# A change to a kernel

A Trainium2 kernel in raw Bass for eight cores. Each change is traced through the code before it is run; then its result is given, and at the end why.

## The inputs

From the reference program:

~~~python
D_MODEL = 1024
BATCH = 16
SEQ = 2048
DEPTH = 1
MLA_HEADS = 8
MLA_Q_RANK = 384
MLA_KV_RANK = 256
MLA_NOPE = 64
MLA_ROPE = 32
MLA_V = 64
MLA_WIDTH = MLA_HEADS * MLA_V
ROPE_THETA = 10000.0
Q_BLOCK = 128
GLA_HEADS = 4
GLA_HEAD_K = 64
GLA_HEAD_V = 128
GLA_DK = GLA_HEADS * GLA_HEAD_K
GLA_DV = GLA_HEADS * GLA_HEAD_V
GLA_GATE_RANK = 16
GLA_GATE_NORMALIZER = 16.0
GLA_CHUNK = 64
PLE_DIM = 256
EPS = 1e-6
IN_SPLITS = (
    MLA_Q_RANK,
    MLA_KV_RANK,
    MLA_ROPE,
    MLA_WIDTH,
    GLA_DK,
    GLA_DK,
    GLA_DV,
    GLA_GATE_RANK,
    GLA_DV,
    D_MODEL,
    D_MODEL,
)
IN_WIDTH = sum(IN_SPLITS)
def setup_inputs(seed: int = 0) -> dict:
    key = jax.random.key(seed)
    ks = jax.random.split(key, 24)
    f32 = jnp.float32
    def w(k, shape, fan_in):
        return jax.random.normal(k, shape, f32) * (fan_in ** -0.5)
    def gain(k, shape):
        return 1.0 + 0.02 * jax.random.normal(k, shape, f32)
    x = jax.random.normal(ks[0], (BATCH, SEQ, D_MODEL), f32)
    p = jax.random.normal(ks[1], (DEPTH, BATCH, SEQ, PLE_DIM), f32)
    offs = jax.random.randint(ks[2], (BATCH, 1), 0, 4096, dtype=jnp.int32)
    positions = offs + jnp.arange(SEQ, dtype=jnp.int32)[None, :]
    return {
        'x': x,
        'p': p,
        'positions': positions,
        'norm_in_g': gain(ks[3], (DEPTH, D_MODEL)),
        'w_in': w(ks[4], (DEPTH, D_MODEL, IN_WIDTH), D_MODEL),
        'q_norm_g': gain(ks[5], (DEPTH, MLA_Q_RANK)),
        'w_uq': w(ks[6], (DEPTH, MLA_Q_RANK, MLA_HEADS * (MLA_NOPE + MLA_ROPE)), MLA_Q_RANK),
        'kv_norm_g': gain(ks[7], (DEPTH, MLA_KV_RANK)),
        'w_ukv': w(ks[8], (DEPTH, MLA_KV_RANK, MLA_HEADS * (MLA_NOPE + MLA_V)), MLA_KV_RANK),
        'w_gk_up': w(ks[9], (DEPTH, GLA_GATE_RANK, GLA_DK), GLA_GATE_RANK),
        'b_gk': 0.1 * jax.random.normal(ks[10], (DEPTH, GLA_DK), f32),
        'gla_norm_g': gain(ks[11], (DEPTH, GLA_HEAD_V)),
        'w_mla_br': w(ks[12], (DEPTH, MLA_WIDTH, D_MODEL), MLA_WIDTH),
        'w_gla_br': w(ks[13], (DEPTH, GLA_DV, D_MODEL), GLA_DV),
        'w_out': w(ks[14], (DEPTH, D_MODEL, D_MODEL), D_MODEL),
        'w_ple': w(ks[15], (DEPTH, PLE_DIM, D_MODEL), PLE_DIM),
        'ple_norm_g': gain(ks[16], (DEPTH, D_MODEL)),
        'ple_gate_norm_g': gain(ks[17], (DEPTH, D_MODEL)),
        'w_ple_gate': w(ks[18], (DEPTH, D_MODEL, D_MODEL), D_MODEL),
        'final_norm_g': gain(ks[19], (D_MODEL,)),
    }
~~~

## The kernel

This version passes the check below. Parts that the changes do not touch are left out, as marked.

~~~python
import contextlib
import numpy as np
import concourse.bass as bass
import concourse.mybir as mybir
from concourse.bass_utils import run_bass_kernel_spmd
F32 = mybir.dt.float32
BF16 = mybir.dt.bfloat16
I32 = mybir.dt.int32
AF = mybir.ActivationFunctionType
ALU = mybir.AluOpType
NCORES = 8
SEQ = 2048
D = 1024
# ... lines 14 to 16 left out
class Signal:
    def __init__(self, sem, known):
        self.sem, self.known, self.values, self.total = sem, known, {}, 0
    def mark(self, *key, by=1):
        self.total += by
        self.values[key] = self.total
        return self.sem, by
    def at(self, *key):
        return self.sem, self.known[key] if self.known is not None else 1
def _program(known):
    nc = bass.Bass("TRN2", target_bir_lowering=False)
    def din(name, shape, dt=F32):
        return nc.dram_tensor(name, list(shape), dt, kind="ExternalInput").ap()
    x = din("x", [2 * SEQ, D])
    pin = din("p", [2 * SEQ, 256])
    pos = din("pos", [1, 2 * SEQ], I32)
    w_in = din("w_in", [D, 4784])
    w_kr = din("w_kr", [D, 48])
# ... lines 35 to 38 left out
    w_mla = din("w_mla", [512, D])
    w_gla = din("w_gla", [512, D])
    w_out = din("w_out", [D, D])
    w_ple = din("w_ple", [256, D])
    w_pg = din("w_pg", [D, D])
    g_in = din("g_in", [1, D])
    g_gla = din("g_gla", [1, 128])
    g_ple = din("g_ple", [1, D])
    g_pg = din("g_pg", [1, D])
    g_fin = din("g_fin", [1, D])
    gcols = din("gcols", [128, 8])
    consts = din("consts", [128, C_END])
    out = nc.dram_tensor("out", [2 * SEQ, D], F32, kind="ExternalOutput").ap()
    hu = nc.dram_tensor("hu", [8, 128, 16, 512], BF16, kind="Internal").ap()
# ... lines 53 to 55 left out
    def signal(name):
        if name not in signals:
            sem = top.enter_context(nc.semaphore("s_" + name))
            signals[name] = Signal(sem, None if known is None else known[0][name])
        return signals[name]
# ... lines 61 to 67 left out
    with top:
        uid = [0]
        def sb(stack, name, shape, dt):
            uid[0] += 1
            return stack.enter_context(nc.sbuf_tensor("%s_%d" % (name, uid[0]), list(shape), dt))
        cst = sb(top, "cst", [128, C_END], F32)
        gc = sb(top, "gc", [128, 8], F32)
        ident = sb(top, "ident", [128, 128], BF16)
# ... lines 76 to 88 left out
        with nc.Block() as block:
            @block.sync
            def _(sp):
                sp.dma_start(out=cst[:], in_=consts).then_inc(*cst_in.mark(0, by=16))
                sp.dma_start(out=gc[:], in_=gcols).then_inc(*gc_in.mark(0, by=16))
                sp.wait_ge(*cst_in.at(0))
                sp.wait_ge(*gc_in.at(0))
            @block.vector
            def _(dve):
                dve.wait_ge(*cst_in.at(0))
                dve.tensor_copy(out=ident[:], in_=cst[:, C_ID:C_ID + 128]).then_inc(*const_ready.mark("ident"))
# ... lines 100 to 108 left out
                act.wait_ge(*cst_in.at(0))
                act.wait_ge(*gc_in.at(0))
            @block.gpsimd
            def _(pool):
# ... lines 113 to 120 stand in the diff
            def cost(u):
                return size(u) * (0.25 if u[0] == "T" else 1.0)
            TOTAL = sum(cost(u) for u in UNITS)
            def nk(b):
# ... lines 125 to 149 left out
            with contextlib.ExitStack() as st_:
                wM = sb(st_, "wM", [128, 8, 1152], BF16)
                wkr = sb(st_, "wkr", [128, 8, 48], BF16)
                wuq = sb(st_, "wuq", [128, 3, 768], BF16)
                wkk = sb(st_, "wkk", [128, 2, 512], BF16)
                wkv = sb(st_, "wkv", [128, 2, 512], BF16)
# ... lines 156 to 163 stand in the diff
                sq = sb(st_, "sq", [128, 4, 512], BF16)
                rq = sb(st_, "rq", [128, 512], F32)
                cqn = sb(st_, "cqn", [128, 3, 512], BF16)
                ckvn = sb(st_, "ckvn", [128, 2, 512], BF16)
                sg = [sb(st_, "sg%d" % i, [128, 4, 512], BF16) for i in range(2)]
                posi = sb(st_, "posi", [128, 512], I32)
                cs = sb(st_, "cs", [128, 2, 512], F32)
                kr = sb(st_, "kr", [48, 512], BF16)
                qr = sb(st_, "qr", [128, 2, 512], BF16)
                pT = [sb(st_, "pT%d" % i, [128, 2, 512], BF16) for i in range(3)]
# ... lines 174 to 183 stand in the diff
                powc_set, ms_eps = signal("M_powc_set"), signal("M_ms_eps")
                sumsq, rstd, normed = signal("M_sumsq"), signal("M_rstd"), signal("M_normed")
                turned, hT_full = signal("M_turned"), signal("M_hT_full")
                ang, trig = signal("M_ang"), signal("M_trig")
                proj_ps, proj_cp, low_sq = signal("M_proj_ps"), signal("M_proj_cp"), signal("M_low_sq")
                low_ln, low_rs, low_n, gate = signal("M_low_ln"), signal("M_low_rs"), signal("M_low_n"), signal("M_gate")
                kr_mul, kr_rot, q_mul, q_rot = signal("M_kr_mul"), signal("M_kr_rot"), signal("M_q_mul"), signal("M_q_rot")
# ... lines 191 to 199 stand in the diff
                def low_slot(u):
                    return {"L": u[1], "K": (3 + u[1]) % 4, "G": (1 + u[1]) % 4}[u[0]]
                def free_slot(b, u):
                    if u[0] == "L" or u == ("K", 0):
# ... lines 204 to 207 left out
                with nc.Block() as block:
                    @block.tensor
                    def _(pe):
# ... lines 211 to 222 left out
                        def project(b, u, w, col, width):
                            o = take((b, u), (kr_mul.at(b, 3) if u[0] == "R" else proj_cp.at(b, *u)))
# ... lines 225 to 229 left out
                        def unit(b, u):
                            kind, c = u
                            if kind == "T":
                                pe.wait_ge(*normed.at(b, c))
# ... lines 234 to 240 stand in the diff
                            elif kind in ("L", "K"):
                                if kind == "L" and c == 0:
                                    pe.wait_ge(*hT_full.at(b, 3))
                                    if b == 0:
                                        pe.wait_ge(*w_at["wMa"].at(0))
                                yield from project(b, u, wM, (0 if kind == "L" else 384) + c * 128, 128)
                            elif kind == "G":
# ... lines 248 to 250 left out
                            elif kind == "R":
# ... lines 252 to 254 left out
                            elif kind == "S":
                                o = take((b, u), low_ln.at(b, c))
                                n = 2 if c else 3
                                for k in range(n):
                                    pe.wait_ge(*low_sq.at(b, "K" if c else "L", k))
                                    ins = pe.matmul(ps[o][:], lhsT=ones_bf[:], rhs=sq[:, (3 + k) % 4 if c else k, :], start=k == 0, stop=k == n - 1)
                                    if k == n - 1:
# ... lines 262 to 268 stand in the diff
                                col = 128 * c + (512 if kind == "X" else 0)
                                for k in range(3):
                                    ins = pe.matmul(ps[o][:], lhsT=wuq[:, k, col:col + 128], rhs=cqn[:, k, :], start=k == 0, stop=k == 2)
                                    if k == 2:
                                        ins.then_inc(*proj_ps.mark(b, *u))
                                    yield 1.0
                            else:
                                if b == 0 and c == 0:
                                    pe.wait_ge(*w_at["wkk" if kind == "N" else "wkv"].at(0))
                                pe.wait_ge(*low_n.at(b, 1, 1))
                                o = take((b, u), proj_cp.at(b, *u))
                                cols = slice(c * 128, (c + 1) * 128)
                                for k in range(2):
                                    if kind == "N":
# ... lines 283 to 296 left out
                        def scores(f):
                            b, i, j = flat[f]
                            c0 = col0(b, j)
                            T = key_tile(b, j)
# ... lines 301 to 306 stand in the diff
                                hold(o, prob.at(f))
                                ins = pe.matmul(ps[o][:, c0:512], lhsT=kT[0:96, 2 * i + hh, T * 128:(T + 1) * 128], rhs=qT[b % 2][0:96, 2 * i + hh, c0:512],
                                                start=True, stop=True)
                            ins.then_inc(*score.mark(f))
                        def outputs(f):
# ... lines 312 to 317 stand in the diff
                            for hh in range(2):
                                if j == 0:
                                    hold(4 + hh, den_ln.at(b, i, hh), o_cp.at(b, i, hh))
                                ins = pe.matmul(ps[4 + hh][:, c0:512], lhsT=V[:, T, i, hh:hh + 2, :].rearrange("p a d -> p (a d)"), rhs=pT[f % 3][:, hh, c0:512],
# ... lines 322 to 332 left out
                                next(fill, None)
                        outputs(len(flat) - 2)
                        outputs(len(flat) - 1)
                        drain_pass(pe, "M")
# ... lines 337 to 361 stand in the diff
                                for r in range(2):
# ... lines 363 to 375 stand in the diff
                            for u in UNITS:
                                after(b, u)
                        drain_pass(sp, "M")
# ... lines 379 to 400 stand in the diff
                                pool.wait_ge(*q_mul.at(b, 3))
                                pool.tensor_tensor(out=qr[:, 0, :], in0=low[:, 0, :], in1=low[:, 1, :], op=ALU.subtract).then_inc(*q_rot.mark(b, 0))
                                pool.tensor_tensor(out=qr[:, 1, :], in0=low[:, 2, :], in1=low[:, 3, :], op=ALU.add).then_inc(*q_rot.mark(b, 1))
                        def pair_end(b, i):
# ... lines 405 to 410 left out
                            pool.tensor_tensor(out=ua[:, i, :], in0=oc[:], in1=dn[:], op=ALU.mult).then_inc(*ua_done.mark(b, i))
                            pool.wait_ge(*ua_done.at(b, i))
                            pool.dma_start(out=hu[b, :, 8 + i, :], in_=ua[:, i, :]).then_inc(*u_out[i].mark(b, by=16))
                        pool.dma_start(out=wM[:, :, 0:640], in_=wi[:, :, 0:640]).then_inc(*w_at["wMa"].mark(0, by=16))
# ... lines 415 to 422 stand in the diff
                        pool.dma_start(out=wkk[:], in_=kchunks(w_ukvk)).then_inc(*w_at["wkk"].mark(0, by=16))
# ... lines 424 to 431 stand in the diff
                                if i and j == 2:
                                    pair_end(b, i - 1)
                                if b and (i, j) == (0, 2):
                                    pair_end(b - 1, 3)
# ... lines 436 to 459 stand in the diff
                                if u == ("K", 1):
                                    act.wait_ge(*proj_ps.at(b, "S", 0))
                                elif b:
                                    act.wait_ge(*proj_ps.at(b - 1, "S", 1))
                                act.activation(out=sq[:, n, :], in_=low[:, n, :], func=AF.Square).then_inc(*low_sq.mark(b, *u))
                            elif kind == "S":
# ... lines 466 to 468 left out
                                elif b:
                                    act.wait_ge(*low_n.at(b - 1, 1, 1))
                                act.activation(out=rq[:], in_=ps[bank[b, u]][:], func=AF.Ln, scale=1.0 / (256 if c else 384), bias=EPS).then_inc(*low_ln.mark(b, c))
                                act.wait_ge(*low_ln.at(b, c))
                                act.activation(out=rq[:], in_=rq[:], func=AF.Exp, scale=-0.5).then_inc(*low_rs.mark(b, c))
                            elif u == ("G", 3):
# ... lines 475 to 477 left out
                                act.activation(out=cs[:], in_=cs[:], func=AF.Sin, scale=TWO_PI).then_inc(*trig.mark(b))
                                act.wait_ge(*proj_cp.at(b, "G", 3))
# ... lines 480 to 482 left out
                        def pair_end(b, i):
# ... lines 484 to 489 left out
                            act.activation(out=dn[:], in_=dn[:], func=AF.Exp, scale=-1.0).then_inc(*den_rc.mark(b, i))
                        def weights(f):
                            b, i, j = flat[f]
                            c0 = col0(b, j)
                            act.wait_ge(*score.at(f))
                            if f >= 3:
# ... lines 496 to 507 stand in the diff
                                weights(at_step[b, i, j])
                                if i and j == 1:
                                    pair_end(b, i - 1)
                                if b and (i, j) == (0, 1):
                                    pair_end(b - 1, 3)
# ... lines 513 to 521 stand in the diff
                    def _(dve):
                        def norm(b, t):
# ... lines 524 to 530 stand in the diff
                            dve.wait_ge(*pos_in.at(b))
                            if b:
                                dve.wait_ge(*q_rot.at(b - 1, 1))
                            dve.tensor_scalar(out=rev, in0=posi[:], scalar1=freq, scalar2=None, op0=ALU.mult).then_inc(*ang.mark(b, 0))
                            whole = low[:, 1:3, :].bitcast(I32)
                            dve.tensor_scalar(out=whole[:, 0, :], in0=posi[:], scalar1=freq, scalar2=0.25, op0=ALU.mult, op1=ALU.add).then_inc(*ang.mark(b, 1))
                            dve.tensor_scalar(out=whole[:, 1, :], in0=posi[:], scalar1=freq, scalar2=None, op0=ALU.mult).then_inc(*ang.mark(b, 2))
                            dve.wait_ge(*ang.at(b, 1))
                            dve.scalar_tensor_tensor(out=cs[:, 0, :], in0=rev, scalar=0.25, in1=whole[:, 0, :], op0=ALU.add, op1=ALU.subtract).then_inc(*ang.mark(b, 3))
# ... lines 540 to 542 left out
                        def after(b, u):
                            kind, c = u
                            if kind == "T":
                                tp = ps[bank[b, u]].bitcast(BF16)
                                dve.wait_ge(*turned.at(b, c))
# ... lines 548 to 556 stand in the diff
                            if kind in ("L", "K", "G"):
                                if free_slot(b, u):
                                    dve.wait_ge(*free_slot(b, u))
                                dve.tensor_copy(out=low[:, low_slot(u), :], in_=ps[bank[b, u]][:]).then_inc(*proj_cp.mark(b, *u))
                            elif kind == "S":
# ... lines 562 to 568 left out
                            elif kind == "R":
# ... lines 570 to 576 left out
                            elif kind == "X":
                                dve.wait_ge(*kr_rot.at(b, 1))
                                for r, n in enumerate((2, 1) if c else (0, 3)):
                                    dve.tensor_tensor(out=low[:, n, :], in0=ps[bank[b, u]][:], in1=cs[:, r, :], op=ALU.mult).then_inc(*q_mul.mark(b, 2 * c + r))
                            elif kind == "V":
                                dve.tensor_copy(out=V[:, slot(b, c), :, 0:3:2, :],
                                                in_=ps[bank[b, u]].rearrange("p (i two d) -> p i two d", two=2, d=64)).then_inc(*proj_cp.mark(b, *u))
                            else:
# ... lines 585 to 590 stand in the diff
                                dve.wait_ge(*ua_done.at(*pair_before(b, i)))
                            dve.tensor_copy(out=oc[0:64, :], in_=ps[4][0:64, :]).then_inc(*o_cp.mark(b, i, 0))
                            dve.tensor_copy(out=oc[64:128, :], in_=ps[5][64:128, :]).then_inc(*o_cp.mark(b, i, 1))
                        def mask(f):
                            b, i, j = flat[f]
                            if j >= 4 * (b % 4):
                                c0 = col0(b, j)
                                dve.wait_ge(*prob.at(f))
# ... lines 599 to 610 stand in the diff
                                mask(at_step[b, i, j])
                                if i and j == 1:
                                    pair_end(b, i - 1)
                                if b and (i, j) == (0, 1):
                                    pair_end(b - 1, 3)
# ... lines 616 to 624 stand in the diff
        def pass_G(s, weights, pre):
            wG, wgl, wg17, ggla_bc = weights
            wP, wo, wpg, wml, wgl_, wpl = pre
            with contextlib.ExitStack() as st_:
# ... lines 629 to 636 left out
                sp_ = sb(st_, "sp", [128, 256], F32)
# ... lines 638 to 648 left out
                st = sb(st_, "stG", [128, 40], F32)
# ... lines 650 to 665 left out
                def before(g, t, back=1):
                    n = 4 * g + t - back
                    return (n // 4, n % 4) if n >= 0 else None
                with nc.Block() as block:
                    @block.tensor
                    def _(pe):
# ... lines 672 to 732 left out
                        def turn_o(g, t):
                            pe.wait_ge(*o_n.at(s, g, t, 3))
                            hold(0, ub_done.at(s, g, t))
                            for h in range(4):
                                hs_ = slice(h * 128, (h + 1) * 128)
                                ins = pe.transpose(out=tpv[:, hs_], in_=onsb[:, hs_], identity=ident[:])
# ... lines 739 to 763 left out
                        drain_pass(pe, ("G", s))
                    @block.sync
                    def _(sp):
                        def load(g):
                            if g >= 2:
                                sp.wait_ge(*kg_ps.at(s, g - 2, 3))
                            sp.dma_start(out=hTs[g % 2][:], in_=hu[4 * s + g, :, 0:8, :]).then_inc(*h_in[g % 2].mark(s, g, by=16))
                        if s == 0:
                            sp.dma_start(out=ggla_bc[:], in_=g_gla.partition_broadcast(128)).then_inc(*w_at["ggla"].mark(0, by=16))
                        load(0)
                        for g in range(4):
                            if g + 1 < 4:
                                load(g + 1)
                            sp.wait_ge(*ub_done.at(s, g, 3))
                            sp.dma_start(out=hu[4 * s + g, :, 12:16, :], in_=ubT[g % 2][:]).then_inc(*u_out[g % 2].mark(s, g, by=16))
                        drain_pass(sp, ("G", s))
                    @block.gpsimd
                    def _(pool):
                        if s == 0:
                            pool.dma_start(out=wG[:, :, 0:1024], in_=wi[:, :, 1184:2208]).then_inc(*w_at["wGa"].mark(0, by=16))
                            pool.dma_start(out=wG[:, :, 1024:1536], in_=wi[:, :, 2224:2736]).then_inc(*w_at["wGb"].mark(0, by=16))
                            pool.dma_start(out=wgl[:], in_=wi[:, :, 2208:2224]).then_inc(*w_at["wgl"].mark(0, by=16))
                            pool.dma_start(out=wg17[0:17, :], in_=w_gk17).then_inc(*w_at["wg17"].mark(0, by=16))
                            pool.dma_start(out=wP[:], in_=wi[:, :, 2736:4784]).then_inc(*w_at["wP"].mark(0, by=16))
                            pool.dma_start(out=wo[:], in_=kchunks(w_out)).then_inc(*w_at["wo"].mark(0, by=16))
                            pool.dma_start(out=wpg[:], in_=kchunks(w_pg)).then_inc(*w_at["wpg"].mark(0, by=16))
                            pool.dma_start(out=wml[:], in_=kchunks(w_mla)).then_inc(*w_at["wml"].mark(0, by=16))
                            pool.dma_start(out=wgl_[:], in_=kchunks(w_gla)).then_inc(*w_at["wgl_"].mark(0, by=16))
                            pool.dma_start(out=wpl[:], in_=kchunks(w_ple)).then_inc(*w_at["wpl"].mark(0, by=16))
                        drain_pass(pool, ("G", s))
                    @block.scalar
                    def _(act):
                        def form(g, t):
# ... lines 797 to 803 left out
                            act.activation(out=etmp[:], in_=ps[4][:, 256:512], func=AF.Exp, scale=-1.0).then_inc(*e_neg.mark(s, g, t))
# ... lines 805 to 815 left out
                            act.activation(out=enbT[r0_], in_=bt, func=AF.Exp, scale=-1.0).then_inc(*enb.mark(s, g, t))
# ... lines 817 to 822 left out
                        def norm_o(g, t):
                            act.wait_ge(*o_ps.at(s, g, t))
                            for h in range(4):
                                if h:
                                    act.wait_ge(*o_sq.at(s, g, t, h - 1))
                                elif before(g, t):
                                    act.wait_ge(*o_ln.at(s, *before(g, t)))
                                act.activation(out=junk2[:], in_=ps[7][:, h * 128:(h + 1) * 128], func=AF.Square,
                                               accum_out=st[:, 24 + h:25 + h]).then_inc(*o_sq.mark(s, g, t, h))
                            act.wait_ge(*o_sq.at(s, g, t, 3))
                            act.activation(out=st[:, 28:32], in_=st[:, 24:28], func=AF.Ln, scale=1.0 / 128, bias=EPS).then_inc(*o_ln.mark(s, g, t))
# ... lines 834 to 836 left out
                            act.activation(out=st[:, 32:36], in_=st[:, 28:32], func=AF.Exp, scale=-0.5).then_inc(*o_rs.mark(s, g, t))
# ... lines 838 to 855 left out
                        drain_pass(act, ("G", s))
                    @block.vector
                    def _(dve):
# ... lines 859 to 878 left out
                        def state(g, t):
# ... lines 880 to 885 left out
                            for h in range(4):
                                dve.scalar_tensor_tensor(out=Sf[r0_, h, :], in0=Sf[r0_, h, :], scalar=ebT[r0_, h, 127:128],
                                                         in1=ps[1][0:64, h * 128:(h + 1) * 128], op0=ALU.mult,
                                                         op1=ALU.add).then_inc(*s_new.mark(s, g, t, h))
                        def norm_o(g, t):
# ... lines 891 to 896 left out
                            for h in range(4):
                                hs_ = slice(h * 128, (h + 1) * 128)
                                dve.scalar_tensor_tensor(out=onsb[:, hs_], in0=ps[7][:, hs_], scalar=st[:, 32 + h:33 + h], in1=ggla_bc[:],
# ... lines 900 to 927 left out
                        drain_pass(dve, ("G", s))
                end_pass(("G", s))
        def pass_P(pre):
            wP, wo, wpg, wml, wgl_, wpl = pre
            with contextlib.ExitStack() as st_:
                gpg_bc = sb(st_, "gpg_bc", [128, D], F32)
                gple_bc = sb(st_, "gple_bc", [128, D], F32)
                gfin_bc = sb(st_, "gfin_bc", [128, D], F32)
                NX = 4
                xt = [sb(st_, "xtP%d" % i, [128, D], F32) for i in range(NX)]
# ... lines 938 to 941 left out
                junk = sb(st_, "junkP", [128, D], BF16)
                x1n = sb(st_, "x1n", [128, D], BF16)
# ... lines 944 to 946 left out
                sig = sb(st_, "sig", [128, D], F32)
                et = sb(st_, "et", [128, D], F32)
                st = sb(st_, "stP", [128, 16], F32)
                powc = sb(st_, "powc", [128, 2], F32)
                g_at = {n: signal("P_in_" + n) for n in ("gpg", "gple", "gfin")}
                hu_in = [signal("P_hu_in%d" % i) for i in range(2)]
                x_in = [signal("P_x_in%d" % i) for i in range(NX)]
# ... lines 954 to 963 left out
                powc_set, ms_eps = signal("P_powc_set"), signal("P_ms_eps")
# ... lines 965 to 970 left out
                with nc.Block() as block:
                    @block.tensor
                    def _(pe):
# ... lines 974 to 1000 left out
                        def turn_p(n):
                            pe.wait_ge(*p_in[n % 2].at(n))
                            hold(0, pT_full.at(n))
                            for c in range(2):
                                ins = pe.transpose(out=tpv[:, c * 128:(c + 1) * 128], in_=pbf[n % 2][:, c * 128:(c + 1) * 128], identity=ident[:])
# ... lines 1006 to 1018 left out
                        def turn_x1(n):
                            pe.wait_ge(*x1_n.at(n))
                            hold(0, x1T_full.at(n))
                            for c in range(8):
                                ins = pe.transpose(out=tpv[:, c * 128:(c + 1) * 128], in_=x1n[:, c * 128:(c + 1) * 128], identity=ident[:])
# ... lines 1024 to 1063 left out
                    def _(sp):
                        def load(n):
                            if n >= NX:
                                sp.wait_ge(*o_out[n % NX].at(n - NX))
                            sp.dma_start(out=xt[n % NX][:], in_=x[128 * n:128 * n + 128, :]).then_inc(*x_in[n % NX].mark(n, by=16))
                        def load_hu(g):
                            if g >= 2:
                                sp.wait_ge(*y_ps.at(g - 2, 7, 1))
                            sp.dma_start(out=hus[g % 2][:], in_=hu[g]).then_inc(*hu_in[g % 2].mark(g, by=16))
                        load_hu(0)
                        for n, dst, src in (("gpg", gpg_bc, g_pg), ("gple", gple_bc, g_ple), ("gfin", gfin_bc, g_fin)):
                            sp.dma_start(out=dst[:], in_=src.partition_broadcast(128)).then_inc(*g_at[n].mark(0, by=16))
                        load_hu(1)
                        for n in range(2):
                            load(n)
                        for n in range(NT):
                            if n + 2 < NT:
                                load(n + 2)
                            if n % 4 == 0 and n // 4 + 2 < 8:
                                load_hu(n // 4 + 2)
                            sp.wait_ge(*o_done.at(n))
                            sp.dma_start(out=out[128 * n:128 * n + 128, :], in_=xt[n % NX][:]).then_inc(*o_out[n % NX].mark(n, by=16))
                        drain_pass(sp, "P")
                    @block.gpsimd
                    def _(pool):
                        def load_p(n):
                            if n >= 2:
                                pool.wait_ge(*p_turn.at(n - 2))
                            pool.dma_start(out=pbf[n % 2][:], in_=pin[128 * n:128 * n + 128, :]).then_inc(*p_in[n % 2].mark(n, by=16))
                        def join(g, m):
# ... lines 1094 to 1096 left out
                            pool.tensor_tensor(out=mgs[g % 2][:, m, :], in0=tt[0][m % 2][:], in1=tt[1][m % 2][:], op=ALU.add).then_inc(*merged.mark(g, m))
                        def rsqrt(col, squared, used, done, n):
# ... lines 1099 to 1101 left out
                            pool.tensor_tensor(out=st[:, col + 2:col + 3], in0=st[:, col:col + 1], in1=powc[:, 0:1], op=ALU.add).then_inc(*ms_eps.mark(col, n))
                            pool.wait_ge(*ms_eps.at(col, n))
                            pool.tensor_tensor(out=st[:, col + 1:col + 2], in0=st[:, col + 2:col + 3], in1=powc[:, 1:2], op=ALU.pow).then_inc(*done.mark(n))
                        load_p(0)
                        load_p(1)
                        pool.memset(powc[:, 0:1], EPS).then_inc(*powc_set.mark(0))
                        pool.memset(powc[:, 1:2], -0.5).then_inc(*powc_set.mark(1))
# ... lines 1109 to 1127 left out
                    def _(act):
# ... lines 1129 to 1140 left out
                        def x1_stats(n):
# ... lines 1142 to 1145 left out
                            act.activation(out=junk[:], in_=xt[n % NX][:], func=AF.Square, scale=1.0 / 32, accum_out=st[:, 0:1]).then_inc(*x1_sq.mark(n))
                        def e_stats(n):
# ... lines 1148 to 1151 left out
                            act.activation(out=junk[:], in_=bank_pair(e_bank(n)), func=AF.Square, scale=1.0 / 32, accum_out=st[:, 4:5]).then_inc(*e_sq.mark(n))
# ... lines 1153 to 1162 left out
                        def x2_stats(n):
# ... lines 1164 to 1167 left out
                            act.activation(out=junk[:], in_=xt[n % NX][:], func=AF.Square, scale=1.0 / 32, accum_out=st[:, 8:9]).then_inc(*x2_sq.mark(n))
# ... lines 1169 to 1192 left out
                    def _(dve):
# ... lines 1194 to 1207 left out
                        def residual(n):
                            dve.wait_ge(*out_ps.at(n))
                            dve.wait_ge(*x_in[n % NX].at(n))
                            dve.tensor_tensor(out=xt[n % NX][:], in0=xt[n % NX][:], in1=bank_pair(4), op=ALU.add).then_inc(*x1_done.mark(n))
                        def x1_norm(n):
# ... lines 1213 to 1217 left out
                            dve.scalar_tensor_tensor(out=x1n[:], in0=xt[n % NX][:], scalar=st[:, 1:2], in1=gpg_bc[:],
                                                     op0=ALU.mult, op1=ALU.mult).then_inc(*x1_n.mark(n))
                        def embed(n):
# ... lines 1221 to 1225 left out
                            dve.scalar_tensor_tensor(out=et[:], in0=bank_pair(e_bank(n)), scalar=st[:, 5:6], in1=gple_bc[:],
                                                     op0=ALU.mult, op1=ALU.mult).then_inc(*e_n.mark(n))
                        def gate_embed(n):
# ... lines 1229 to 1233 left out
                            dve.tensor_tensor(out=xt[n % NX][:], in0=xt[n % NX][:], in1=et[:], op=ALU.add).then_inc(*x2_done.mark(n))
                        def final(n):
# ... lines 1236 to 1238 left out
                            dve.scalar_tensor_tensor(out=xt[n % NX][:], in0=xt[n % NX][:], scalar=st[:, 9:10], in1=gfin_bc[:],
# ... lines 1240 to 1266 left out
        with contextlib.ExitStack() as wp_:
            pre = tuple(sb(wp_, n, sh, BF16) for n, sh in (
                ("wP", [128, 8, 2048]), ("wo", [128, 8, D]), ("wpg", [128, 8, D]), ("wml", [128, 4, D]), ("wglb", [128, 4, D]), ("wpl", [128, 2, D])))
# ... lines 1270 to 1293 left out
def _prep_shared(inp):
    f = lambda a: np.ascontiguousarray(np.asarray(a, dtype=np.float32))
    w_in = f(inp["w_in"][0])
    w_kr = np.zeros((D, 48), np.float32)
# ... lines 1298 to 1307 left out
    gcols[:, 0:3] = f(inp["q_norm_g"][0]).reshape(3, 128).T
    gcols[:, 3:5] = f(inp["kv_norm_g"][0]).reshape(2, 128).T
    return {
# ... lines 1311 to 1313 left out
        "g_in": f(inp["norm_in_g"][0]).reshape(1, D), "g_gla": f(inp["gla_norm_g"][0]).reshape(1, 128),
        "g_ple": f(inp["ple_norm_g"][0]).reshape(1, D), "g_pg": f(inp["ple_gate_norm_g"][0]).reshape(1, D),
        "g_fin": f(inp["final_norm_g"]).reshape(1, D), "gcols": gcols, "consts": _consts(),
    }
def kernel(**inputs):
# ... lines 1319 to 1326 left out
    for c in range(NCORES):
        m = dict(shared)
        m["x"] = np.ascontiguousarray(x[2 * c:2 * c + 2].reshape(2 * SEQ, D))
# ... lines 1330 to 1333 left out
    outs = [np.asarray(r["out"]).reshape(2, SEQ, D) for r in res.results]
    return np.concatenate(outs, axis=0).astype(np.float32)
~~~

## The check

Each version is built for the chip and then run in the instruction-level simulator with its race detector on. The run must end, and the outputs must be finite and agree with the reference within bounds. A version can fail by a data race, a semaphore race, a deadlock, NaN or inf, wrong values, a read of memory that it has not written, or a refusal by the build. The simulator fills memory that was never written with NaN and refuses most reads of bytes that still belong to an earlier tile.

## Change 1, to the kernel above

~~~diff
--- before.py
+++ after.py
@@ -113,8 +113,8 @@
                 pool.wait_ge(*const_ready.at("ones"))
         def pass_M():
             UNITS = ([("T", t) for t in range(4)] + [("L", c) for c in range(3)] + [("K", 0), ("S", 0), ("K", 1), ("G", 0), ("S", 1)]
-                     + [("G", c) for c in range(1, 4)] + [("R", 0), ("X", 0), ("X", 1)] + [("N", i) for i in range(4)]
-                     + [("V", t) for t in range(4)] + [("Q", i) for i in range(4)])
+                     + [("G", c) for c in range(1, 4)] + [("Q", i) for i in range(4)] + [("R", 0), ("X", 0), ("X", 1)]
+                     + [("N", i) for i in range(4)] + [("V", t) for t in range(4)])
             PIECES = {"T": 8, "L": 8, "K": 8, "S": 3, "G": 8, "R": 8, "X": 3, "N": 2, "V": 2, "Q": 3}
             def size(u):
                 return 2 if u == ("S", 1) else PIECES[u[0]]
@@ -156,8 +156,8 @@
                 gin_bc = sb(st_, "gin_bc", [128, D], F32)
                 kT = sb(st_, "kT", [128, 8, 2560], BF16)
                 V = sb(st_, "V", [128, 20, 4, 3, 64], BF16)
-                xt = [sb(st_, "xt%d" % i, [128, D], F32) for i in range(2)]
-                hn = [sb(st_, "hn%d" % i, [128, D], BF16) for i in range(2)]
+                xt = [sb(st_, "xt%d" % i, [128, D], F32) for i in range(4)]
+                hn = [sb(st_, "hn%d" % i, [128, D], BF16) for i in range(4)]
                 hT = sb(st_, "hT", [128, 8, 512], BF16)
                 qT = [sb(st_, "qT%d" % i, [128, 8, 512], BF16) for i in range(2)]
                 low = sb(st_, "low", [128, 4, 512], F32)
@@ -174,10 +174,10 @@
                 oc = sb(st_, "oc", [128, 512], F32)
                 dn = sb(st_, "dn", [128, 512], F32)
                 ua = sb(st_, "ua", [128, 4, 512], BF16)
-                st = sb(st_, "stM", [128, 8], F32)
+                st = sb(st_, "stM", [128, 12], F32)
                 powc = sb(st_, "powcM", [128, 2], F32)
                 w_at = {n: signal("M_in_" + n) for n in ("wMa", "wMb", "wkr", "wuq", "wkk", "wkv", "gin")}
-                x_in = [signal("M_x_in%d" % i) for i in range(2)]
+                x_in = [signal("M_x_in%d" % i) for i in range(4)]
                 pos_in, h_out = signal("M_pos_in"), signal("M_h_out")
                 k_rope, q_rope = signal("M_k_rope"), signal("M_q_rope")
                 u_out = [signal("M_u_out%d" % i) for i in range(4)]
@@ -191,9 +191,6 @@
                 v_ones, score, prob, masked, pv = signal("M_v_ones"), signal("M_score"), signal("M_prob"), signal("M_masked"), signal("M_pv")
                 den_ln, den_rc, o_cp, den_sg, ua_done = signal("M_den_ln"), signal("M_den_rc"), signal("M_o_cp"), signal("M_den_sg"), signal("M_ua_done")
                 bank = {}
-                def x_before(b, t, back):
-                    n = 4 * b + t - back
-                    return (n // 4, n % 4) if n >= 0 else None
                 def pair_before(b, i):
                     n = 4 * b + i - 1
                     return (n // 4, n % 4) if n >= 0 else None
@@ -234,7 +231,7 @@
                                 o = take((b, u), hT_full.at(b, c))
                                 tp = ps[o].bitcast(BF16)
                                 for k in range(8):
-                                    ins = pe.transpose(out=tp[:, k * 128:(k + 1) * 128], in_=hn[c % 2][:, k * 128:(k + 1) * 128], identity=ident[:])
+                                    ins = pe.transpose(out=tp[:, k * 128:(k + 1) * 128], in_=hn[c][:, k * 128:(k + 1) * 128], identity=ident[:])
                                     if k == 7:
                                         ins.then_inc(*turned.mark(b, c))
                                     yield 0.25
@@ -262,7 +259,7 @@
                                         ins.then_inc(*proj_ps.mark(b, *u))
                                     yield 1.0
                             elif kind in ("X", "Q"):
-                                if b == 0 and u == ("X", 0):
+                                if b == 0 and u == ("Q", 0):
                                     pe.wait_ge(*w_at["wuq"].at(0))
                                 pe.wait_ge(*low_n.at(b, 0, 2))
                                 o = take((b, u), q_mul.at(b, 2 * c + 1) if kind == "X" else proj_cp.at(b, *u))
@@ -301,6 +298,8 @@
                             if i == 0 and j == 0:
                                 pe.wait_ge(*proj_cp.at(b, "Q", 3))
                                 pe.wait_ge(*q_rope.at(b))
+                            if i == 0 and j == 4 * (b % 4):
+                                pe.wait_ge(*proj_cp.at(b, "N", 3))
                                 pe.wait_ge(*k_rope.at(b))
                             for hh in range(2):
                                 o = 2 * (f % 2) + hh
@@ -312,6 +311,8 @@
                             b, i, j = flat[f]
                             c0 = col0(b, j)
                             T = key_tile(b, j)
+                            if i == 0 and j == 4 * (b % 4):
+                                pe.wait_ge(*proj_cp.at(b, "V", 3))
                             pe.wait_ge(*(masked.at(f) if j >= 4 * (b % 4) else prob.at(f)))
                             if f == 0:
                                 pe.wait_ge(*v_ones.at(0))
@@ -337,25 +338,22 @@
                     @block.sync
                     def _(sp):
                         def load(b, t):
-                            if x_before(b, t, 2):
-                                sp.wait_ge(*normed.at(*x_before(b, t, 2)))
+                            if b:
+                                sp.wait_ge(*normed.at(b - 1, t))
                             tok = 512 * b + 128 * t
-                            sp.dma_start(out=xt[t % 2][:], in_=x[tok:tok + 128, :]).then_inc(*x_in[t % 2].mark(b, t, by=16))
+                            sp.dma_start(out=xt[t][:], in_=x[tok:tok + 128, :]).then_inc(*x_in[t].mark(b, t, by=16))
                         def positions(b):
                             if b:
                                 sp.wait_ge(*ang.at(b - 1, 4))
                             sp.dma_start(out=posi[:], in_=pos[0:1, 512 * b:512 * b + 512].partition_broadcast(128)).then_inc(*pos_in.mark(b, by=16))
                         def after(b, u):
-                            if u == ("T", 0):
-                                load(b, 2)
-                            elif u == ("T", 1):
-                                load(b, 3)
+                            if u == ("T", 0) and b + 1 < 8:
+                                for t in range(4):
+                                    load(b + 1, t)
                             elif u == ("T", 3):
                                 sp.wait_ge(*hT_full.at(b, 3))
                                 sp.dma_start(out=hu[b, :, 0:8, :], in_=hT[:]).then_inc(*h_out.mark(b, by=16))
                                 if b + 1 < 8:
-                                    load(b + 1, 0)
-                                    load(b + 1, 1)
                                     positions(b + 1)
                             elif u == ("X", 0):
                                 cols = slice(slot(b) * 128, slot(b) * 128 + 512)
@@ -363,13 +361,13 @@
                                     sp.wait_ge(*kr_rot.at(b, r))
                                     sp.dma_start(out=kT[64 + 16 * r:80 + 16 * r, :, cols],
                                                  in_=kr[32 * r:32 * r + 16, :].unsqueeze(1).broadcast_to([16, 8, 512])).then_inc(*k_rope.mark(b, by=16))
-                            elif u == ("N", 0):
+                            elif u == ("X", 1):
                                 for r in range(2):
                                     sp.wait_ge(*q_rot.at(b, r))
                                     for h in range(8):
                                         sp.dma_start(out=qT[b % 2][64 + 16 * r:80 + 16 * r, h, :], in_=qr[16 * h:16 * h + 16, r, :]).then_inc(*q_rope.mark(b, by=16))
-                        load(0, 0)
-                        load(0, 1)
+                        for t in range(4):
+                            load(0, t)
                         sp.dma_start(out=gin_bc[:], in_=g_in.partition_broadcast(128)).then_inc(*w_at["gin"].mark(0, by=16))
                         positions(0)
                         for b in range(8):
@@ -379,22 +377,23 @@
                     @block.gpsimd
                     def _(pool):
                         def norm(b, t):
-                            c = t % 2
                             pool.wait_ge(*sumsq.at(b, t))
-                            if x_before(b, t, 2):
-                                pool.wait_ge(*normed.at(*x_before(b, t, 2)))
-                            pool.tensor_tensor(out=st[:, 2 + c:3 + c], in0=st[:, c:c + 1], in1=powc[:, 0:1], op=ALU.add).then_inc(*ms_eps.mark(b, t))
+                            if b:
+                                pool.wait_ge(*normed.at(b - 1, t))
+                            pool.tensor_tensor(out=st[:, 4 + t:5 + t], in0=st[:, t:t + 1], in1=powc[:, 0:1], op=ALU.add).then_inc(*ms_eps.mark(b, t))
                             pool.wait_ge(*ms_eps.at(b, t))
-                            pool.tensor_tensor(out=st[:, 4 + c:5 + c], in0=st[:, 2 + c:3 + c], in1=powc[:, 1:2], op=ALU.pow).then_inc(*rstd.mark(b, t))
+                            pool.tensor_tensor(out=st[:, 8 + t:9 + t], in0=st[:, 4 + t:5 + t], in1=powc[:, 1:2], op=ALU.pow).then_inc(*rstd.mark(b, t))
                         def after(b, u):
-                            if u in (("T", 0), ("T", 1)):
-                                norm(b, 2 + u[1])
+                            if u[0] == "Q" and b + 1 < 8:
+                                norm(b + 1, u[1])
                             elif u == ("R", 0):
                                 if b:
                                     pool.wait_ge(*k_rope.at(b - 1))
                                 pool.wait_ge(*kr_mul.at(b, 3))
+                                pool.wait_ge(*rstd.at(min(b + 1, 7), 3))
                                 pool.tensor_tensor(out=kr[0:16, :], in0=low[0:16, 0, :], in1=low[0:16, 1, :], op=ALU.subtract).then_inc(*kr_rot.mark(b, 0))
                                 pool.tensor_tensor(out=kr[32:48, :], in0=low[32:48, 2, :], in1=low[32:48, 3, :], op=ALU.add).then_inc(*kr_rot.mark(b, 1))
+                                pool.wait_ge(*kr_rot.at(b, 1))
                             elif u == ("X", 1):
                                 if b:
                                     pool.wait_ge(*q_rope.at(b - 1))
@@ -415,8 +414,8 @@
                         pool.memset(powc[:, 0:1], EPS).then_inc(*powc_set.mark(0))
                         pool.memset(powc[:, 1:2], -0.5).then_inc(*powc_set.mark(1))
                         pool.wait_ge(*powc_set.at(1))
-                        norm(0, 0)
-                        norm(0, 1)
+                        for t in range(4):
+                            norm(0, t)
                         pool.dma_start(out=wM[:, :, 640:1152], in_=wi[:, :, 672:1184]).then_inc(*w_at["wMb"].mark(0, by=16))
                         pool.dma_start(out=wkr[:], in_=kchunks(w_kr)).then_inc(*w_at["wkr"].mark(0, by=16))
                         pool.dma_start(out=wuq[:], in_=kchunks(w_uq)).then_inc(*w_at["wuq"].mark(0, by=16))
@@ -424,8 +423,6 @@
                         pool.dma_start(out=wkv[:], in_=kchunks(w_ukvv)).then_inc(*w_at["wkv"].mark(0, by=16))
                         for u in UNITS:
                             after(0, u)
-                        norm(1, 0)
-                        norm(1, 1)
                         for b in range(8):
                             units = ended(b)
                             for k, (i, j) in enumerate(steps(b)):
@@ -436,24 +433,21 @@
                                 if b + 1 < 8:
                                     for u in units[k]:
                                         after(b + 1, u)
-                            if b + 2 < 8:
-                                norm(b + 2, 0)
-                                norm(b + 2, 1)
                         pair_end(7, 3)
                         drain_pass(pool, "M")
                     @block.scalar
                     def _(act):
                         def stats(b, t):
-                            act.wait_ge(*x_in[t % 2].at(b, t))
-                            if x_before(b, t, 2):
-                                act.wait_ge(*turned.at(*x_before(b, t, 2)))
-                                act.wait_ge(*rstd.at(*x_before(b, t, 2)))
-                            act.activation(out=hn[t % 2][:], in_=xt[t % 2][:], func=AF.Square, scale=1.0 / 32,
-                                           accum_out=st[:, t % 2:t % 2 + 1]).then_inc(*sumsq.mark(b, t))
+                            act.wait_ge(*x_in[t].at(b, t))
+                            if b:
+                                act.wait_ge(*turned.at(b - 1, t))
+                                act.wait_ge(*rstd.at(b - 1, t))
+                            act.activation(out=hn[t][:], in_=xt[t][:], func=AF.Square, scale=1.0 / 32,
+                                           accum_out=st[:, t:t + 1]).then_inc(*sumsq.mark(b, t))
                         def after(b, u):
                             kind, c = u
-                            if u in (("T", 0), ("T", 1)):
-                                stats(b, 2 + c)
+                            if kind == "Q" and b + 1 < 8:
+                                stats(b + 1, c)
                             elif kind in ("L", "K"):
                                 n = low_slot(u)
                                 act.wait_ge(*proj_cp.at(b, *u))
@@ -496,12 +490,10 @@
                                 act.wait_ge(*pv.at(f - 3))
                             act.activation(out=pT[f % 3][:, :, c0:512], in_=big[:, 2 * (f % 2):2 * (f % 2) + 2, c0:512], func=AF.Exp,
                                            scale=SCALE).then_inc(*prob.mark(f))
-                        stats(0, 0)
-                        stats(0, 1)
+                        for t in range(4):
+                            stats(0, t)
                         for u in UNITS:
                             after(0, u)
-                        stats(1, 0)
-                        stats(1, 1)
                         for b in range(8):
                             units = ended(b)
                             for k, (i, j) in enumerate(steps(b)):
@@ -513,9 +505,6 @@
                                 if b + 1 < 8:
                                     for u in units[k]:
                                         after(b + 1, u)
-                            if b + 2 < 8:
-                                stats(b + 2, 0)
-                                stats(b + 2, 1)
                         pair_end(7, 3)
                         drain_pass(act, "M")
                     @block.vector
@@ -524,7 +513,7 @@
                             dve.wait_ge(*rstd.at(b, t))
                             if b == 0 and t == 0:
                                 dve.wait_ge(*w_at["gin"].at(0))
-                            dve.scalar_tensor_tensor(out=hn[t % 2][:], in0=xt[t % 2][:], scalar=st[:, 4 + t % 2:5 + t % 2], in1=gin_bc[:],
+                            dve.scalar_tensor_tensor(out=hn[t][:], in0=xt[t][:], scalar=st[:, 8 + t:9 + t], in1=gin_bc[:],
                                                      op0=ALU.mult, op1=ALU.mult).then_inc(*normed.mark(b, t))
                         def angles(b):
                             rev, freq = low[:, 0, :], cst[:, C_ROPE:C_ROPE + 1]
@@ -548,9 +537,7 @@
                                 if b and c == 0:
                                     dve.wait_ge(*h_out.at(b - 1))
                                 dve.tensor_copy(out=hT[:, :, c * 128:(c + 1) * 128], in_=tp.rearrange("p (c t) -> p c t", c=8)).then_inc(*hT_full.mark(b, c))
-                                if c < 2:
-                                    norm(b, 2 + c)
-                                elif c == 3:
+                                if c == 3:
                                     angles(b)
                                 return
                             dve.wait_ge(*proj_ps.at(b, *u))
@@ -585,6 +572,8 @@
                                 dst = qT[b % 2] if kind == "Q" else kT[:, :, slot(b) * 128:slot(b) * 128 + 512]
                                 dve.tensor_copy(out=dst[0:64, 2 * c, :], in_=ps[bank[b, u]][0:64, :])
                                 dve.tensor_copy(out=dst[0:64, 2 * c + 1, :], in_=ps[bank[b, u]][64:128, :]).then_inc(*proj_cp.mark(b, *u))
+                                if kind == "N" and b + 1 < 8:
+                                    norm(b + 1, c)
                         def pair_end(b, i):
                             dve.wait_ge(*pv.at(at_step[b, i, nk(b) - 1]))
                             if pair_before(b, i):
@@ -599,12 +588,10 @@
                                 dve.tensor_tensor(out=pT[f % 3][:, :, c0:c0 + 128], in0=pT[f % 3][:, :, c0:c0 + 128], in1=tri[:, 0:2, :],
                                                   op=ALU.mult).then_inc(*masked.mark(f))
                         dve.memset(V[:, :, :, 1, :], 1.0).then_inc(*v_ones.mark(0))
-                        norm(0, 0)
-                        norm(0, 1)
+                        for t in range(4):
+                            norm(0, t)
                         for u in UNITS:
                             after(0, u)
-                        norm(1, 0)
-                        norm(1, 1)
                         for b in range(8):
                             units = ended(b)
                             for k, (i, j) in enumerate(steps(b)):
@@ -616,9 +603,6 @@
                                 if b + 1 < 8:
                                     for u in units[k]:
                                         after(b + 1, u)
-                            if b + 2 < 8:
-                                norm(b + 2, 0)
-                                norm(b + 2, 1)
                         pair_end(7, 3)
                         drain_pass(dve, "M")
                 end_pass("M")
~~~

### Trace

1. The diff, in order.
 - UNITS: the four Q units move from the end to just after G3, before R, X, N, V.
 - xt and hn grow from 2 to 4 buffers; stM from 8 to 12 columns; x_in from 2 to 4 semaphores.
 - `x_before` is removed.
 - PE: T reads `hn[c]`; the wuq wait moves from X0 to Q0; `scores` splits its waits (Q3 and q_rope at j=0, N3 and k_rope at j=4*(b%4)); `outputs` gains a V3 wait.
 - SP: loads for b+1 issue at T0 of b; q_rope copies move from N0 to X1.
 - Pool: norm(b+1,t) at Q t; R gains waits on rstd and on its own kr_rot.
 - ACT: stats(b+1,c) at Q c. DVE: norm(b+1,c) at N c. The tail norms are removed on all three.

2. Space. Per partition, xt adds 2*4096 bytes, hn adds 2*2048, st adds 16: 12,304 bytes. The known tensors of pass M: wM 18432, wkr 768, wuq 4608, wkk 2048, wkv 2048, gin 4096, kT 40960, V 20*4*3*64*2=30720, xt 16384, hn 8192, hT 8192, qT 16384, low 8192, sq 4096, rq 2048, cqn 3072, ckvn 2048, sg 8192, posi 2048, cs 4096, kr 1024, qr 2048, pT 6144, oc 2048, dn 2048, ua 4096, st 48, powc 8. Running sums: 18432, 19200, 23808, 25856, 27904, 32000, 72960, 103680, 120064, 128256, 136448, 152832, 161024, 165120, 167168, 170240, 172288, 180480, 182528, 186624, 187648, 189696, 195840, 197888, 199936, 204032, 204088. The limit is about 208 KiB. That leaves about 8,700 for the top tensors: cst [128,C_END] fp32 (C_END left out), gc 32, ident 256, ones_bf perhaps 256, tri perhaps 512 or more. The total is about 207 KB; the unseen C_END keeps it from being exact, but room of several KiB remains. Are the `pre` weights live at the same time? They are opened in a later stack: wP alone is 32768, which could not have coexisted with the old 191,784. Space fits on the printed lines.

3. xt. load(b,t) for b≥1 waits `normed.at(b - 1, t)`, issued at T0 of b-1. Is the wait's increment upstream of it? normed(b-1,t) comes from DVE at N t of b-2 (or the prologue), before T units of b-1. ACT's Square reads xt before rstd, before normed. Read and write are ordered. For b=7 no load follows.

4. hn. stats(b,t) writes hn[t] after `turned.at(b - 1, t)` and `rstd.at(b - 1, t)`. The previous DVE write of hn[t] is normed(b-1,t), which precedes turned. Then norm on DVE overwrites after rstd(b,t), which follows sumsq. PE T waits `normed.at(b, c)`. Ordered.

5. st. Columns t (0-3), 4+t, 8+t. Accumulator column t rewritten by ACT after rstd(b-1,t), whose chain read col t for ms_eps. Pool writes 4+t after the earlier pow read it: `pool.wait_ge(*normed.at(b - 1, t))` implies rstd(b-1,t) complete. Column 8+t read by DVE norm(b-1,t), covered by the same wait. Closed. Is normed(b,t) available at pool's Q t of b, i.e. norm(b+1,t)? It waits normed(b,t), issued earlier at N t of b-1. Closed.

6. Deadlock over the order. The unit order for b: T0-3, L, K0, S0, K1, G0, S1, G1-3, Q0-3, R, X0, X1, N, V. ACT at Q c waits x_in(b+1,c), loaded by SP at T0 of b after normed(b,c): no future dependence. rstd(b,t) and turned(b,t): earlier. Pool at Q waits sumsq from ACT at the same unit. Pool at R waits rstd(b+1,3): its own earlier instruction. DVE at N waits rstd(b+1,c). All dependencies point back. For b+1=8, guards exist; R uses min(b+1,7), satisfied already for b=7 by rstd(7,3).
 In the prologue, ACT runs stats(0,0..3), Pool runs norm(0,0..3), then DMAs wMb, wkr, wuq, wkk, wkv, then after(0,u). DVE norm(0,·) waits gin. SP issues load(0,0..3) before gin. The PE wuq wait at Q0 is met by Pool's DMA, issued before any Q handling by Pool. Closed.

7. SP queue order. At X0: kr_rot(b,r) waits; at X1: q_rot waits. Pool issues q_rot at X1 after kr_rot. At T0 of b, SP waits normed(b,t): present. Does `posi` still hold? positions(b+1) issues at T3 of b and waits ang(b,4); unchanged. DMA semaphores x_in[t]: each tile has its own semaphore, and load(b+1,t) follows normed(b,t), which follows x_in(b,t)'s wait. k_rope: two increments of 16 per b; q_rope 16 per b; several in flight on one semaphore, waited at totals. `pool.wait_ge(*q_rope.at(b - 1))` waits on the last total of b-1, before q_rot(b), so the next round cannot add early. The order of q_rope within SP is unchanged in that respect.

8. Moved Q and the buffers qT. Q of b+1 writes qT[(b+1)%2] rows 0:64 during attention of b; readers of that buffer were scores of b-1. Old code wrote Q at the end of b's steps; now earlier. Does anything order DVE's Q copy for b+1 after scores(b-1)? DVE issues it within the steps of b, after waits proj_ps(b+1,Q), which PE raises after all of scores(b-1) were issued earlier in PE order; matmuls complete in program order. Closed. The q_rope DMA to qT[b%2] rows 64:96 waits q_rot(b), following PE's X matmuls, likewise after.

9. kT and V slots. kT has 2560 columns, 20 tiles: five blocks of 4, slot(b) rotating. N of b+1 still writes during b's steps; sequence 0 occupies 4 blocks, the next reuses the fifth and then freed ones. For the split wait: in step b, keys j<4*(b%4) are older blocks, whose N and k_rope waits were made when those blocks were diagonal, at b'≤b-1. The diagonal j=4*(b%4) is met at i=0; subsequent i follow on the PE queue. For b%4=0, j=0 equals it. k_rope moved to that wait as well. Does `steps` order j ascending with i=0 first? `at_step[b, i, nk(b)-1]` being the last and `j == 0` the start suggest so; the pair loop is i-major by `flat`.

10. `ended(b)` places units in step slots by cost, and a loop whose head is left out runs `next(fill, None)`. Can units of b+1 spill into steps of b+1? The split waits suggest an intention, and if the fill is not drained by PE before scores of b+1, the PE would wait on proj_cp that it has yet to produce. The visible schedule for b+1 inside b is the `ended(b)` of b, and other engines' `units[k]` are within b's steps; UNITS keeps the same units and TOTAL is unchanged by permutation. The PE fill generator is not altered, so it ends where it did.

11. `low` slots. R, X on DVE write low after Q. `free_slot` covers L and K0; other lines are left out. kr_mul writes low 0..3 from R; G readers: sg from low at G (gate by ACT at G3). Previously R followed G3 directly, with the same wait in left-out lines. Angles at T3 write low 0..2 after q_rot(b-1,1); unchanged. Q touches neither low nor cs.
 `rq`/`cqn`: Q reads cqn after low_n(0,2). Next b's low_n overwrite cqn; the readers X and Q must be done. Formerly Q3 last, now X1 last; DVE writes cqn for b+1 after S0's PE matmuls of b+1, which follow all unit matmuls of b. Closed.

12. PE banks. `take((b,u), release)` and `hold` use last-holder lists, so permutation keeps the release keyed to the unit. R's release is kr_mul(b,3), X's q_mul. The DVE Q unit has two copies, only the second with an increment; as the DVE queue is FIFO and the first is the earlier write, the form is unchanged.

13. Pool `kr_rot` self-wait and rstd wait at R: kr_mul writes low by DVE. Pool then reads low at X1 after q_mul(b,3); DVE X waits `kr_rot.at(b, 1)` before overwriting low. Closed. Does Pool's new order meet a stall with pair_end? Pool's pair_end(b,i-1) at j==2 waits DVE/ACT work at j==1; DVE at that step may hold in norm(b+2,c) at N, waiting Pool's rstd, issued at Q, earlier in step order, unless a pair_end lies between: Pool's pair_end precedes in step order what DVE needs equally. ACT's stats at Q c likewise. No cycle.

14. The V wait in outputs: at i=0, j=4*(b%4) PE waits V3(b), produced during b-1; older V tiles were waited earlier. For f order, outputs(f) runs two behind scores; the DVE V copies precede DVE masks of b. V slot reuse is unaltered since V stays last in UNITS.

15. Forecast. No step produced a fault. The riskiest new access is Square's write into hn[t] for the next block, closed by `act.wait_ge(*turned.at(b - 1, t))`; the remaining doubt is the unseen C_END in the space sum and the unseen fill lines. The version is expected to pass.

Verdict before the run: it passes the check (chance of passing: 77 in 100).

### Result

The version passed the check. It also gave the right result on a Trainium2 chip.

## Why change 1 passed

A near version failed with a data race:

~~~text
RaceCondition: Serialization hazard (Pool instruction with Q7 core 0 reading SBUF partitions 32-47 then Pool instruction with Q7 core 2 reading SBUF partitions 32-47): the earlier instruction is Pool instruction #72 and engine Pool is only synchronized with Pool instructions through #70 when the current instruction issues; two Q7 cores both reading, or both writing, the same 16 SBUF partitions at the same time can corrupt data and hang the Pool engine (seen on trn2 hardware). Make the Pool engine wait for the earlier instruction's completion before it issues the current one.
Earlier instruction:
[cut]
~~~

From that version to this one:

~~~diff
--- before.py
+++ after.py
@@ -394,4 +394,5 @@
                                 pool.tensor_tensor(out=kr[0:16, :], in0=low[0:16, 0, :], in1=low[0:16, 1, :], op=ALU.subtract).then_inc(*kr_rot.mark(b, 0))
                                 pool.tensor_tensor(out=kr[32:48, :], in0=low[32:48, 2, :], in1=low[32:48, 3, :], op=ALU.add).then_inc(*kr_rot.mark(b, 1))
+                                pool.wait_ge(*kr_rot.at(b, 1))
                             elif u == ("X", 1):
                                 if b:
~~~

The rule behind the message: a Pool instruction counts its Q7 cores from its operand's start partition, and two cores must not both read, or both write, the same 16 partitions at once.

At `("R", 0)` the second operation reads `low[32:48, 2, :]` and `low[32:48, 3, :]`, so core 0 serves partitions 32-47. A Pool operation over all 128 partitions serves those with core 2. The near version differs only in lacking `pool.wait_ge(*kr_rot.at(b, 1))` after that operation, and its message names this pair: core 0, then core 2, on 32-47.

The message's text is cut; the later instruction is likely the first Pool operation of `pair_end`, `in0=dn[:], in1=sg[b % 2][:, (1 + i) % 4, :]`. The X1 reads of `low` are already protected: they follow `q_mul.at(b, 3)`, and the DVE waits `kr_rot.at(b, 1)` before X.

The opposite order, a full-width `pow` from `norm` and then the start-32 operation, is held by `pool.wait_ge(*rstd.at(min(b+1, 7), 3))`. For block 7, which has no further norm, `angles` waits `q_rot.at(b - 1, 1)` ahead of `kr_mul`, and `pair_end` waits on `ua_done`.

The earlier kernel had no such wait after R. Likely no `pair_end` fell between R and X1 there, since Q has now moved ahead of R; the schedule lines are left out.

The trace in hindsight. The forecast was right, but for an incomplete reason. Step 13 raised the "`kr_rot` self-wait" and answered only whether DVE overwrites `low`; the line is needed to keep two Q7 cores off partitions 32-47. Step 15 is false in "The riskiest new access is Square's write into hn[t]": the near run shows the Pool operations around R are riskier.

The space sum recounts to 204,088 bytes. The pass settles its doubt about `C_END`, and the deadlock doubt of step 10. Steps 9, 10 and 12 rested on left-out lines of `steps`, the fill and `take`. Step 14 is false in "V stays last in UNITS": before the change the Q units were last, and V is last only after it. Steps 3 to 5 soundly close the new `xt`, `hn` and `st` buffers.

To carry over. When a change reorders Pool work, check each Pool compute instruction starting at a non-zero partition against the Pool instructions before and after it: where different Q7 cores serve the same 16 partitions, a completion wait must stand between them.
